# A change to a kernel

A Trainium2 kernel in Tile. Each change is traced through the code before it is run; then its result is given, and at the end why.

## The inputs

From the reference program:

~~~python
D_MODEL = 1024
BATCH = 1
SEQ = 256
DEPTH = 1
DEC_BATCH = 1
DEC_SEQ = 256
PAST_LEN = 128
GRID_W = 64
NA_HEADS = 16
NA_HEAD_DIM = 64
NA_WIDTH = NA_HEADS * NA_HEAD_DIM
WIN_R = 8
WIN_C = 16
QCB = WIN_C
KCB = 2 * WIN_C
NCB = GRID_W // QCB
SSD_EXPAND = 2
D_INNER = SSD_EXPAND * D_MODEL
SSD_HEAD_DIM = 64
SSD_HEADS = D_INNER // SSD_HEAD_DIM
SSD_GROUPS = 8
SSD_STATE = 128
SSD_CONV = 5
SSD_CHUNK = 128
CONV_CH = D_INNER + 2 * SSD_GROUPS * SSD_STATE
MEM_TOKENS = 256
MEM_HEADS = 4
MEM_HEAD_DIM = 256
MEM_WIDTH = MEM_HEADS * MEM_HEAD_DIM
N_BRANCH = 3
D_FF = 2816
IN_SIZES = (NA_WIDTH, NA_WIDTH, NA_WIDTH, MEM_WIDTH, D_INNER, CONV_CH, 2 * SSD_HEADS, N_BRANCH * D_MODEL)
IN_WIDTH = 3 * NA_WIDTH + MEM_WIDTH + D_INNER + CONV_CH + 2 * SSD_HEADS + N_BRANCH * D_MODEL
RMS_EPS = 1e-6
NEG_INF = -1e30
kernel_name = 'hybrid_na_ssd_memory_encoder'
_first_inputs = setup_inputs
_narrow_inputs = setup_inputs
~~~

The reference program's inputs, by name, type and shape:

~~~text
x_prompt: float32 [1, 256, 1024]
x_sample: float32 [1, 256, 1024]
mem_prompt: float32 [1, 256, 1024]
mem_sample: float32 [1, 256, 1024]
ffn1_norm: float32 [1, 1024]
ffn1_w_gate: float32 [1, 1024, 2816]
ffn1_w_up: float32 [1, 1024, 2816]
ffn1_w_down: float32 [1, 2816, 1024]
mix_norm: float32 [1, 1024]
w_in: float32 [1, 1024, 13376]
na_q_norm: float32 [1, 64]
na_k_norm: float32 [1, 64]
na_rpb: float32 [1, 16, 15, 31]
conv_w: float32 [1, 5, 4096]
conv_b: float32 [1, 4096]
dt_bias_f: float32 [1, 32]
dt_bias_b: float32 [1, 32]
a_log_f: float32 [1, 32]
a_log_b: float32 [1, 32]
ssd_d: float32 [1, 32]
ssd_norm: float32 [1, 2048]
mem_norm: float32 [1, 1024]
w_mem_kv: float32 [1, 1024, 2048]
mem_q_norm: float32 [1, 256]
mem_k_norm: float32 [1, 256]
w_br_na: float32 [1, 1024, 1024]
w_br_ssd: float32 [1, 2048, 1024]
w_br_mem: float32 [1, 1024, 1024]
w_out: float32 [1, 1024, 1024]
ffn2_norm: float32 [1, 1024]
ffn2_w_gate: float32 [1, 1024, 2816]
ffn2_w_up: float32 [1, 1024, 2816]
ffn2_w_down: float32 [1, 2816, 1024]
~~~

## The kernel

This version passes the check below. Parts that the changes do not touch are left out, as marked.

~~~python
from collections import deque
import numpy as np
import concourse.bass as bass
from concourse import mybir
F32 = mybir.dt.float32
F32R = mybir.dt.float32r
I32 = mybir.dt.int32
AF = mybir.ActivationFunctionType
ALU = mybir.AluOpType
AX = mybir.AxisListType
PSUM = bass.MemoryType.PSUM
D = 1024
NT = 512
KD = 8
DFF = 2816
CBLOCKS = ((0, 512), (512, 512), (1024, 512), (1536, 512), (2048, 512), (2560, 256))
RING, DEPTH, WARM = 9, 8, 10
PRODUCTS = (1, 2, 5, 6, 3, 7, 4)
BANKS = {1: "A", 2: "D", 5: "C", 6: "A", 3: "C", 7: "A", 4: "A"}
EPS = 1e-6
MAGIC = float(0x5F3759DF)
NEG = -1e30
KEY0 = (0, 8, 24, 32)
STRIP0 = (16, 8, 8, 0)
COL_V, COL_QM, COL_Z, COL_X, COL_B, COL_C, COL_DT, COL_G = (
    2048, 3072, 4096, 6144, 8192, 9216, 10240, 10304)
class Item:
    def __init__(self, src, nk, m, loads, sums=()):
        self.src, self.nk, self.m, self.loads, self.sums = src, nk, m, list(loads), list(sums)
ITEMS = []
def add_item(*args, **kw):
    ITEMS.append(Item(*args, **kw))
    return len(ITEMS) - 1
def plain(mat, k0, nk, col, m):
    n = f"c{len(ITEMS)}"
    return add_item(n, nk, m, [(n, (mat, k0, nk, col, m))])
def seven(p, key, block, nh):
    out = []
    for h in range(nh):
        n = lambda b: f"gu{key}.{h}.{b}"
        blk = lambda b: block(int(b[1]) - 1, int(b[2]) - 1, h)
        loads, src, sums = {1: (["B11"], "B11", []), 2: (["B21"], "B21", []), 5: (["B12"], "B11", [("B11", "B12")]),
                            6: (["B22"], "B11", [("B11", "B22")]), 3: ([], "B22", []), 7: ([], "B12", [("B12", "B22")]),
                            4: (["B21."], "B11", [("B11", "B21.")])}[p]
        _, _, nk, _, m = blk("B11")
        it = add_item(n(src), nk, m, [(n(b), blk(b)) for b in loads], [tuple(n(b) for b in t) for t in sums])
        out.append(("gu", (*key, p, h, nh), [it]))
    return out
def make_plan():
    s = []
    def a(kind, key, mat, col, ks=((0, 8),), m=128):
        s.append((kind, key, [plain(mat, k0, nk, col, m) for k0, nk in ks]))
    def quad(kind, q, mat, col):
        for c in range(4):
            s.append((kind, (q, c), [plain(mat, 2 * c, 2, col, 512)]))
    def ffn(f):
        before = None
        for ci, (c0, w) in enumerate(CBLOCKS + ((DFF, 0),)):
            n, down = w // 256, list(range(4)) if before else []
            def next_down():
                if down:
                    mp = down.pop(0)
                    s.append(("d", (f, ci - 1, mp), [plain(f + "_w_down", before[0], before[1], 256 * mp, 256)]))
            def part(p, ci=ci, c0=c0, w=w, n=n):
                s.extend(seven(p, (f, ci), lambda i, j, h: (f + ("_w_up", "_w_gate")[j], 4 * i + 4 // n * h, 4 // n, c0, w), n))
            if f == "ffn1" and ci == 0:
                for j, mat in enumerate(("_w_up", "_w_gate")):
                    for c in range(4):
                        s.append(("pl", (f, j, c), [plain(f + mat, 2 * c, 2, c0, w)]))
            else:
                for p in PRODUCTS if w else ():
                    if p == 4 and ci == 0:
                        rest = part
                        continue
                    part(p)
                    if p == 1 and ci == 1 and f == "ffn2":
                        rest(4)
                    if p in ((5, 6, 3, 7) if n == 2 else (5, 3, 7, 4)):
                        next_down()
            for _ in range(4):
                next_down()
            before = (c0 // 128, w // 128)
    def gate(br, j):
        a("gate", (br, j), "w_in", COL_G + 1024 * ("na", "ssd", "mem").index(br) + 128 * j)
    def branch(br, j):
        a("br", (br, j), "w_br_" + br, 128 * j, ks=((0, 8), (8, 8)) if br == "ssd" else ((0, 8),))
    ffn("ffn1")
    quad("km", 0, "w_mem_kv", 0)
# ... lines 89 to 104 left out
        for i, (ct, col) in enumerate(((16 + g, COL_B + 128 * g), (24 + g, COL_C + 128 * g), (2 * g, COL_X + 256 * g),
                                       (2 * g + 1, COL_X + 256 * g + 128))):
# ... lines 107 to 120 left out
PLAN = make_plan()
CHUNKS = list(dict.fromkeys(c for it in ITEMS for _, c in it.loads))
OFFS = dict(zip(CHUNKS, np.concatenate([[0], np.cumsum([128 * nk * m for _, _, nk, _, m in CHUNKS])]).tolist()))
WTOTAL = sum(128 * nk * m for _, _, nk, _, m in CHUNKS)
USES, SPLITS = {}, {}
# ... lines 126 to 129 left out
PCOLS = {}
# ... lines 131 to 135 left out
NPAR = _n
NCONST = 128 * 9
KEEP, EARLY, PG, LEND = 6, 4, 54, 4
TEMPS = set("rw e f e2 ca cb xt yq dg jk jn pm pmT nt npT bi st qbd kT nv mq ut mr a2h a2l s1 u2 p5 up sg af sf".split())
class Layer:
    def __init__(self, tc, ctx, aps):
        self.tc, self.nc, self.a = tc, tc.nc, aps
        nc = self.nc
        self.T, self.V, self.S, self.G = nc.tensor, nc.vector, nc.scalar, nc.gpsimd
        pool = lambda name, bufs, **kw: ctx.enter_context(tc.tile_pool(name=name, bufs=bufs, **kw))
# ... lines 146 to 153 left out
        self.dr = pool("dr", 1, space=bass.MemoryType.DRAM)
# ... lines 155 to 163 left out
    def name(self, p):
        self.uid += 1
        return f"{p}{self.uid}"
    def g(self, dt=F32, p="g", shape=(128, 512)):
        pl = self.pt if p in TEMPS else self.pg
        return pl.tile(list(shape), dt, tag="g", name=self.name(p))
    def small(self, n, p="s"):
        return self.ps_.tile([128, n], F32, tag="s%d" % (8 if n <= 8 else 32), name=self.name(p))
    def bank(self, p="m"):
        pl = self.pm if p in ("m", "q", "ac") else self.pd
        return pl.tile([128, 512], F32, tag="m", name=self.name(p))
    def par(self, name, i=0, rows=slice(0, 128)):
        c = PCOLS[name] + i
        return self.params[rows, c:c + 1]
    def link(self, n=1):
        while n and self.chain:
            self.chain.popleft()()
            n -= 1
    def tt(self, out, a, b, op):
        self.V.tensor_tensor(out=out, in0=a, in1=b, op=op)
        self.link()
    def ts(self, out, a, s1, op0, s2=None, op1=None):
        if op1 is None:
            self.V.tensor_scalar(out=out, in0=a, scalar1=s1, scalar2=None, op0=op0)
        else:
            self.V.tensor_scalar(out=out, in0=a, scalar1=s1, scalar2=s2, op0=op0, op1=op1)
        self.link()
    def stt(self, out, a, s, b, op0, op1):
        self.V.scalar_tensor_tensor(out=out, in0=a, scalar=s, in1=b, op0=op0, op1=op1)
        self.link()
    def act(self, out, x, f, **kw):
        self.S.activation(out=out, in_=x, func=f, **kw)
    def sub_hi(self, lo, x, hi):
        self.tt(lo, x, hi.bitcast(F32), ALU.subtract)
    def split_tile(self, x, p):
        hi, lo = self.g(F32R, p + "h"), self.g(F32R, p + "l")
        self.S.copy(hi, x)
        self.sub_hi(lo, x, hi)
        return hi, lo
    def split_gain(self, x, gain, p):
        hi, lo = self.g(F32R, p + "h"), self.g(F32R, p + "l")
        self.act(hi, x, AF.Copy, scale=gain)
        self.stt(lo, x, gain, hi.bitcast(F32), ALU.mult, ALU.subtract)
        return hi, lo
    def rsqrt(self, src, n, inv):
        v, y, t = self.small(n, "v"), self.small(n, "y"), self.small(n, "t")
        V, add = self.V, self.chain.append
        add(lambda: V.tensor_scalar(out=v, in0=src, scalar1=inv, scalar2=EPS, op0=ALU.mult, op1=ALU.add))
        add(lambda: V.tensor_scalar(out=y.bitcast(I32), in0=v.bitcast(I32), scalar1=-0.5, scalar2=MAGIC,
                                    op0=ALU.mult, op1=ALU.add))
        for _ in range(3):
            add(lambda: V.tensor_tensor(out=t, in0=y, in1=y, op=ALU.mult))
            add(lambda: V.scalar_tensor_tensor(out=t, in0=t, scalar=-0.5, in1=v, op0=ALU.mult, op1=ALU.mult))
            add(lambda: V.scalar_tensor_tensor(out=y, in0=t, scalar=1.5, in1=y, op0=ALU.add, op1=ALU.mult))
        return y
    def fetch(self, upto):
        while self.n_made <= min(upto, len(ITEMS) - 1):
            for n, chunk in ITEMS[self.n_made].loads[self.n_part:]:
                if len(self.live) + self.lent >= RING:
                    return
                self.live[n] = t = self.pf.tile([128, 1024], F32, tag="raw", name=self.name("wr"))
                size = chunk[2] * chunk[4]
                src = self.a["w"][OFFS[chunk]:OFFS[chunk] + 128 * size].rearrange("(p n) -> p n", p=128)
                self.nc.sync.dma_start(out=t[:, :size], in_=src)
                self.n_part += 1
            self.n_made, self.n_part = self.n_made + 1, 0
    def drop(self, n):
        self.left[n] -= 1
        if not self.left[n]:
            del self.live[n]
    def sums(self, upto):
        while self.n_sum <= min(upto, len(ITEMS) - 1):
            it = ITEMS[self.n_sum]
            if it.sums:
                self.fetch(self.n_sum)
            for d, x in it.sums:
                assert all(j < self.n_split or j >= self.n_sum for j in SPLITS[d])
                d, v = (self.live[z][:, :it.nk * it.m] for z in (d, x))
                self.tt(d, d, v, ALU.add)
                self.drop(x)
            self.n_sum += 1
    def ahead(self, ci):
        for i in range(self.n_split, min(ci + 3, len(ITEMS))):
# ... lines 247 to 251 left out
            hi = self.pw.tile([128, 1024], F32R, tag="hi", name=self.name("wh"))
            lo = self.pw.tile([128, 1024], F32R, tag="lo", name=self.name("wl"))
            self.S.copy(hi[:, :n], t[:, :n])
            self.tt(lo[:, :n], t[:, :n], hi[:, :n].bitcast(F32), ALU.subtract)
            self.drop(it.src)
            v = lambda z: z[:, :n].rearrange("p (k m) -> p k m", k=it.nk)
            self.split[i] = (v(hi), v(lo))
            self.n_split = i + 1
    def later(self, key, gen, need=()):
        self.queue.append((key, gen, need, self.n_slot))
    def step(self):
        for item in list(self.active) + [None] * self.width:
            if item is None:
# ... lines 265 to 269 left out
                item = self.queue.popleft()
                self.active.append(item)
            try:
                next(item[1])
# ... lines 274 to 276 left out
    def require(self, *keys):
        while not all(k in self.done for k in keys):
            if self.pending:
                self.evacuate()
            self.n_slot += 1
            self.step()
    def evacuate(self):
        p, self.pending = self.pending, []
        for f in p:
            f()
    def run(self):
        self.setup()
        for kind, key, items in PLAN:
# ... lines 290 to 294 left out
            if evac:
                self.pending.append(evac)
            self.step()
            if kind == "gate" and key[0] == "ssd":
                self.step()
            self.n_slot += 1
        self.evacuate()
    def setup(self):
        nc = self.nc
        self.consts = self.pc.tile([128, NCONST], F32, name="consts")
        self.params = self.pc.tile([128, NPAR], F32, name="params")
        dma = nc.sync.dma_start
        self.x = [self.g(p="x") for _ in range(KD)]
        self.warm()
        dma(out=self.params[:, :32], in_=self.a["params"][:, :32])
        for c in range(4):
            for k in (2 * c, 2 * c + 1):
                dma(out=self.x[k], in_=self.a["xT"][:, k, :])
            self.fetch(c)
        dma(out=self.consts[:, :256], in_=self.a["consts"][:, :256])
        self.fetch(6)
        dma(out=self.params[:, 32:], in_=self.a["params"][:, 32:])
        dma(out=self.consts[:, 256:], in_=self.a["consts"][:, 256:])
        c = lambda i, n=1: self.consts[:, 128 * i:128 * (i + n)]
        self.ident, self.ones, self.gele, self.lege = c(0), c(1), c(3, 2), c(6, 2)
        self.tri = (c(2, 2), c(4, 2))
        self.namask = c(8).rearrange("p (n k) -> p n k", n=4)
        self.lots = self.pc.tile([128, 4, 64], F32, name="lots")
        self.half = self.pc.tile([128, 32], F32, name="half")
        self.merged, self.gus = [None] * 8, {}
        self.oraw = {}
        self.o = {}
        self.scr_x = self.dr.tile([KD, 128, NT], F32, name="scr_x")
        self.scr_v = self.dr.tile([NT, D], F32, name="scr_v")
        self.scr_r = self.dr.tile([2, 32, 2, 256], F32, name="scr_r")
        self.scr_o = self.dr.tile([16, 128, NT], F32, name="scr_o")
        self.xs_start("ffn1")
        for k in range(KD):
            if k < 4:
                self.factor_x(1, k, k, 0)
                self.factor_x(0, k, k, 1)
            else:
                self.factor_x(2, k - 4, k, 0)
                self.factor_x(4, k - 4, k, 1)
            if k % 2 and k < 5:
                self.ahead(k // 2 - 2)
        for k in range(4):
            self.later(("X", "ffn1", k), self.t_x(k))
        self.later(("R", "ffn1"), self.t_squares())
        c0 = PCOLS["sn"]
        self.ts(self.half, self.params[:, c0:c0 + 32], 0.5, ALU.mult)
    def warm(self):
        z = self.g(p="af")
        self.G.memset(z, 0.0)
        ps = self.bank("wm")
        for _ in range(WARM):
            self.T.matmul(ps[:, :256], z[:, :128], z[:, :256], start=True, stop=True)
    def xs_start(self, which):
        self.acc, self.gname = None, which
        self.xs = {p: [None, None] for p in (0, *PRODUCTS)}
        self.rf = self.pc.tile([128, 8], F32, name="rf" + which)
    def sq_tile(self, x):
        q = self.g(p="sq")
        self.act(q, x, AF.Square)
        if self.acc is None:
            self.acc = q
        else:
            self.tt(self.acc, self.acc, q, ALU.add)
    def factor(self, p, k):
        if k % 2 == 0:
            n = "a2" if p == 0 else "s"
            self.xs[p][k // 2] = (self.g(F32R, n + "h"), self.g(F32R, n + "l"))
        return (z[:, k % 2 * 256:k % 2 * 256 + 256] for z in self.xs[p][k // 2])
    def factor_x(self, p, k, kt, r):
        hi, lo = self.factor(p, k)
        v, g = self.x[kt][:, 256 * r:256 * r + 256], self.par(self.gname, kt)
        self.act(hi, v, AF.Copy, scale=g)
        self.stt(lo, v, g, hi.bitcast(F32), ALU.mult, ALU.subtract)
    def t_x(self, k):
        gain = lambda k: self.par(self.gname, k)
        half = lambda z: z[:, k % 2 * 256:k % 2 * 256 + 256]
        if k % 2 == 0:
            self.sf = [self.g(p="sf") for _ in range(3)]
        s5, s2, s7 = self.sf
        a1 = self.g(p="af")
        self.act(a1, self.x[k], AF.Copy, scale=gain(k))
        self.stt(half(s5), self.x[k + 4][:, 256:], gain(k + 4), a1[:, 256:], ALU.mult, ALU.subtract)
        self.stt(half(s2), half(s5), -1.0, a1[:, :256], ALU.mult, ALU.subtract)
        self.tt(half(s7), a1[:, :256], a1[:, 256:], ALU.subtract)
        if k % 2 == 0:
            return
# ... lines 386 to 389 left out
        for kk in (k - 1, k):
            v = s2[:, kk % 2 * 256:kk % 2 * 256 + 256]
            self.stt(v, self.x[kk + 4][:, :256], gain(kk + 4), v, ALU.mult, ALU.add)
        hi, lo = self.g(F32R, "sh"), self.g(F32R, "sl")
        self.act(hi, s2, AF.Copy, scale=-1.0)
        self.stt(lo, s2, -1.0, hi.bitcast(F32), ALU.mult, ALU.subtract)
        self.xs[3][k // 2] = (hi, lo)
        self.xs[7][k // 2] = self.split_tile(s7, "s")
    def t_squares(self):
        for k in range(KD):
            self.sq_tile(self.x[k])
            if k % 2:
                yield
        yield from self.t_r(self.acc)
    def t_r(self, acc):
        r = self.rsqrt(self.rows_to_cols(acc)[:, 0:4], 4, 1.0 / D)
        self.link(99)
        self.V.tensor_copy(self.rf[:, :4], r)
        self.ts(self.rf[:, 4:], r, -1.0, ALU.mult)
        self.acc = None
        return
        yield
    def rows_to_cols(self, *accs):
        ps = self.bank("sum")
        for t in range(4):
            for i, acc in enumerate(accs):
                self.T.matmul(ps[:, t:t + 1], acc[:, t * 128:(t + 1) * 128], self.ones[:, 0:1],
                              start=i == 0, stop=i == len(accs) - 1)
        return ps
    def spread(self, col):
        dg = self.g(p="dg")
        for t in range(4):
            self.chain.append(lambda t=t: self.V.tensor_scalar(
                out=dg[:, t * 128:(t + 1) * 128], in0=self.ident, scalar1=col[:, t:t + 1], scalar2=None, op0=ALU.mult))
        return dg
    def spread_mm(self, dg):
        self.link(99)
        ps = self.bank("R")
        for t in range(4):
            s = slice(t * 128, (t + 1) * 128)
            self.T.matmul(ps[:, s], self.ones, dg[:, s], start=True, stop=True)
        return ps
    def t_R(self, acc):
        ps = self.rows_to_cols(acc)
        dg = self.spread(self.rsqrt(ps[:, 0:4], 4, 1.0 / D))
        yield
        ps = self.spread_mm(dg)
        self.R = self.g(p="R")
        self.V.tensor_copy(self.R, ps)
    def unit(self, cis, xs, m=128, bank="m", c0=0, keep=False):
        ps = self.bank(bank)
        n = sum(ITEMS[c].nk for c in cis)
# ... lines 442 to 477 left out
        _, c = key
# ... lines 479 to 519 left out
        def evac():
            for t in range(4):
                if j == 0:
                    o["up", t] = self.g(p="up")
                    self.S.copy(o["up", t], qb[t])
                    continue
                y = o["sg", t // 2, t % 2] = self.g(p="sg")
                self.act(y, qb[t], AF.Silu, scale=self.rf[:, t:t + 1])
                self.stt(y, o.pop(("up", t)), self.rf[:, t:t + 1], y, ALU.mult, ALU.mult)
            if j == 1:
                self.active.append((("h", f, 0), self.t_h(o, 512), (), 0))
        return evac
    def pre_gu(self, key):
        f, ci, p, h, nh = key
        if p == 1 and h == 0:
            if ci == 0:
                self.evacuate()
                self.merged = [None] * 8
            self.gus[ci] = ({}, {})
        self.acc_ps = self.gus[ci][0]
        if p == 5 and h == 0 and ci < 2:
            self.require(*[("X", f, k) for k in range(4)], ("R", f))
# ... lines 542 to 545 left out
        ps = self.product(p, h, nh, cis, w)
# ... lines 547 to 575 left out
    def t_h(self, o, w):
        out = []
        for c in range(w // 128):
            ps = self.bank("hT")
            for r in range(2):
                for t in range(2):
                    self.T.transpose(ps[:, (2 * r + t) * 128:(2 * r + t + 1) * 128],
                                     o["sg", r, t][:, c * 128:(c + 1) * 128], self.ident)
            out.append(self.split_tile(ps, "h"))
            if c % 2 and c < w // 128 - 1:
                yield
        self.h = out
    def pre_d(self, key):
        f, ci, mp = key
        if mp == 0:
            self.require(("h", f, ci))
            if f == "ffn1" and ci == len(CBLOCKS) - 2:
                self.later("mem", self.t_mem())
    def do_d(self, key, cis):
        f, ci, mp = key
        ps = [self.unit(cis, self.h, bank="d", c0=128 * i, keep=i == 0) for i in range(2)]
        end = ci == len(CBLOCKS) - 1
        def evac():
            for i in range(2):
                m = 2 * mp + i
                x = self.x[m]
                self.stt(x, ps[i], 0.5, x, ALU.mult, ALU.add)
                if end and f == "ffn1":
                    self.sq_tile(x)
                    if m == 7:
                        self.later("u", self.t_u(self.acc))
                elif end:
                    self.nc.sync.dma_start(out=self.a["out"][m], in_=x)
        return evac
    def t_mem(self):
# ... lines 611 to 626 left out
        ps = self.rows_to_cols(acc)
        y = self.rsqrt(ps[:, 0:4], 4, 1.0 / D)
        self.link(99)
        self.rm = self.pc.tile([128, 4], F32, name="rm")
        self.V.tensor_copy(self.rm, y)
    def t_u(self, acc):
        yield from self.t_R(acc)
        yield
        self.u = []
        for k in range(KD):
            t = self.g(p="ut")
            self.stt(t, self.x[k], self.par("mix", k), self.R, ALU.mult, ALU.mult)
            self.u.append(self.split_tile(t, "u"))
            self.nc.sync.dma_start(out=self.scr_x[k], in_=self.x[k])
            if k % 2:
                yield
        self.x = None
    def pre_km(self, key):
        self.require("mem")
# ... lines 646 to 650 left out
        def evac():
            raw = []
            for t in range(4):
                r = self.g(p="kr")
                if t % 2:
                    self.act(r, qb[t], AF.Copy, scale=self.rm[:, t:t + 1])
                else:
                    self.ts(r, qb[t], self.rm[:, t:t + 1], ALU.mult)
                raw.append(r)
            self.later(("km", q), self.t_qkm(raw, "mkn", self.o.setdefault("km", {}), q))
# ... lines 661 to 665 left out
        def evac():
            for t in range(4):
                r = self.g(p="vm")
                if t % 2:
                    self.act(r, qb[t], AF.Copy, scale=self.rm[:, t:t + 1])
                else:
                    self.ts(r, qb[t], self.rm[:, t:t + 1], ALU.mult)
                self.o[("vm", key[0], t)] = r
        evac()
    def pre_dt(self, key):
        self.require("u")
    def do_qm(self, key, cis):
# ... lines 678 to 681 left out
        def evac():
            raw = []
            for t in range(4):
                r = self.g(p="qr")
                (self.S.copy if t % 2 else self.V.tensor_copy)(r, qb[t])
                raw.append(r)
            self.later(("qm", q), self.t_qkm(raw, "mqn", self.o.setdefault("qm", {}), q))
            for h in (2 * q, 2 * q + 1):
                for b in range(2):
                    self.later(("am", h, b), self.t_am(h, b), (("qm", q), ("km", q)))
        evac()
    def t_qkm(self, raw, gain, dst, q):
        ss = self.small(8, "ss")
        for t in range(4):
# ... lines 696 to 716 left out
    def t_am(self, h, b):
        qT, kT = self.o["qm"], self.o["km"]
        bs = slice(b * 256, (b + 1) * 256)
        ps = self.bank("am")
# ... lines 721 to 725 left out
        mx, nm, sm, rc = (self.small(2, "mx") for _ in range(4))
        self.V.tensor_reduce(out=mx, in_=ps.rearrange("p (q k) -> p q k", q=2), op=ALU.max, axis=AX.X)
# ... lines 728 to 738 left out
        ps = self.bank("amT")
        for kt in range(2):
            for qt in range(2):
                self.T.transpose(ps[:, kt * 256 + qt * 128:kt * 256 + (qt + 1) * 128],
                                 p[:, qt * 256 + kt * 128:qt * 256 + (kt + 1) * 128], self.ident)
        pT = self.g(p="pmT")
        self.S.copy(pT, ps)
        yield
        ps = self.bank("amo")
        for ct in range(2):
            c0 = (h % 2) * 256 + ct * 128
            for kt in range(2):
                self.T.matmul(ps[:, ct * 256:(ct + 1) * 256], self.o[("vm", h // 2, 2 * b + kt)][:, c0:c0 + 128],
                              pT[:, kt * 256:(kt + 1) * 256], start=kt == 0, stop=kt == 1)
        for ct in range(2):
            k = ("om", 2 * h + ct)
            if k not in self.o:
                self.o[k] = (self.g(F32R, "omh"), self.g(F32R, "oml"))
            hi, lo = self.o[k]
            v = ps[:, ct * 256:(ct + 1) * 256]
            self.S.copy(hi[:, bs], v)
            self.sub_hi(lo[:, bs], v, hi[:, bs])
    def do_v(self, key, cis):
        qb = self.quad(key, cis, self.u)
        if qb is None:
            return None
        q = key[0]
        def evac():
            for t in range(4):
                r = self.g(p="vr")
                (self.S.copy if t % 2 else self.V.tensor_copy)(r, qb[t])
                self.nc.sync.dma_start(out=self.scr_v[t * 128:(t + 1) * 128, q * 512:(q + 1) * 512], in_=r)
        evac()
    def do_q(self, key, cis, which="q"):
# ... lines 773 to 776 left out
        def evac():
            raw = []
            for t in range(4):
                r = self.g(p=which + "r")
                (self.S.copy if t % 2 else self.V.tensor_copy)(r, qb[t])
                raw.append(r)
            self.o[(which, q)] = raw
            self.later((which, q), self.t_qkn(raw))
            if which == "k":
                for pr in range(4 * q, 4 * q + 4):
                    self.later(("na", pr), self.t_na(pr), (("q", q), ("k", q)))
        evac()
    def do_k(self, key, cis):
        return self.do_q(key, cis, "k")
    def t_qkn(self, raw):
        ss = self.small(32, "ns")
        for t in range(4):
            j = self.g(p="jn")
            self.act(j, raw[t], AF.Square)
            self.V.tensor_reduce(out=ss[:, 8 * t:8 * t + 8], in_=j.rearrange("p (h d) -> p h d", h=8), op=ALU.add, axis=AX.X)
        r = self.rsqrt(ss, 32, 1.0 / 64)
        yield
        self.link(99)
        for t in range(4):
            v = raw[t].rearrange("p (h d) -> p h d", h=8)
            self.tt(v, v, r[:, 8 * t:8 * t + 8].unsqueeze(2).to_broadcast([128, 8, 64]), ALU.mult)
    def t_na(self, pr):
        V, S, T = self.V, self.S, self.T
        hf, lp = divmod(pr, 4)
        vt = [self.g(p="nv").rearrange("p (n c) -> p n c", n=4) for _ in range(2)]
        sv = self.scr_v
        for b in range(2):
            for n in range(4):
                src = bass.AP(sv.tensor, sv.offset + (b * 256 + KEY0[n]) * D + pr * 128, [[64 * D, 4], [D, 32], [1, 128]])
                self.nc.sync.dma_start(out=vt[b][:, n, :], in_=src)
        st = self.g(p="st")
        self.nc.sync.dma_start(out=st[:, :192], in_=self.a["strip"][pr])
        qbd = [self.g(p="qbd") for _ in range(2)]
        for z in qbd:
            self.G.memset(z, 0.0)
        cs = slice(lp * 128, (lp + 1) * 128)
        ps = self.bank("qT")
        for t in range(4):
            T.transpose(ps[:, t * 128:(t + 1) * 128], self.o[("q", hf)][t][:, cs], self.ident)
        pv = ps.rearrange("p (b r n c) -> p b n r c", b=2, r=4, n=4)
        for b in range(2):
            qv = qbd[b].rearrange("p (n h r c) -> p n h r c", n=4, h=2, r=4)
            for h in range(2):
                rows = slice(64 * h, 64 * h + 64)
                self.ts(qv[rows, :, h, :, :], pv[rows, b], self.par("qn", 0, rows), ALU.mult)
        yield
        ps = self.bank("kT")
        for t in range(4):
            T.transpose(ps[:, t * 128:(t + 1) * 128], self.o[("k", hf)][t][:, cs], self.ident)
        kT = self.g(p="kT")
        self.act(kT, ps, AF.Copy, scale=self.par("kn"))
        bias = self.g(p="bi")
        bv = bias.rearrange("p (n r k) -> p n r k", n=4, r=4)
        sv4 = st[:, :192].rearrange("p (r k) -> p r k", r=4)
        for n in range(4):
            self.tt(bv[:, n], sv4[:, :, STRIP0[n]:STRIP0[n] + 32],
                    self.namask[:, n:n + 1, :].to_broadcast([128, 4, 32]), ALU.add)
        yield
        if pr < LEND:
            self.lent += 1
            on = self.pf.tile([128, 1024], F32R, tag="raw", name=self.name("on"))
            hi, lo = on[:, :512], on[:, 512:]
        else:
            hi, lo = self.g(F32R, "onh"), self.g(F32R, "onl")
        self.o[("on", pr)] = (hi, lo)
        for b in range(2):
            ps = self.bank("ns")
            q4 = qbd[b].rearrange("p (n q) -> p n q", n=4)
            kv = kT[:, b * 256:(b + 1) * 256].rearrange("p (r k) -> p r k", r=4)
            for n in range(4):
                T.matmul(ps[:, n * 128:(n + 1) * 128].rearrange("p (r k) -> p r k", r=4), q4[:, n, :],
                         kv[:, :, KEY0[n]:KEY0[n] + 32], start=True, stop=True)
            t_ = self.g(p="nt")
            self.stt(t_, ps, 0.125, bias, ALU.mult, ALU.add)
            mx, sm, rc = (self.small(4, "nm") for _ in range(3))
            V.tensor_reduce(out=mx, in_=t_.rearrange("p (n k) -> p n k", n=4), op=ALU.max, axis=AX.X, negate=True)
            for n in range(4):
                v = t_[:, n * 128:(n + 1) * 128]
                self.act(v, v, AF.Exp, bias=mx[:, n:n + 1], accum_out=sm[:, n:n + 1])
            yield
            V.reciprocal(rc, sm)
            for n in range(4):
                v = t_[:, n * 128:(n + 1) * 128]
                self.ts(v, v, rc[:, n:n + 1], ALU.mult)
            yield
            ps = self.bank("nT")
            for n in range(4):
                T.transpose(ps[:, n * 128:(n + 1) * 128], t_[:, n * 128:(n + 1) * 128], self.ident)
            pT = self.g(p="npT")
            S.copy(pT, ps)
            yield
            ps = self.bank("no")
            for n in range(4):
                T.matmul(ps[:, n * 128:(n + 1) * 128], vt[b][:, n, :], pT[:, n * 128:(n + 1) * 128], start=True, stop=True)
            for h in range(2):
                rows = slice(64 * h, 64 * h + 64)
                ov = ps[rows].rearrange("p (n h q) -> p n h q", n=4, h=2)[:, :, h, :].rearrange("p n (r c) -> p n r c", r=4)
                dst = lambda z: z[rows, b * 256:(b + 1) * 256].rearrange("p (r n c) -> p n r c", r=4, n=4)
                S.copy(dst(hi), ov)
                self.tt(dst(lo), ov, dst(hi).bitcast(F32), ALU.subtract)
            if b == 0:
                yield
    def do_gate(self, key, cis):
        br, j = key
        if key == ("ssd", 0):
            self.os, self.width = {}, 4
            for g in range(EARLY):
                self.later(("os", g), self.t_os(g), (("ssd", g),))
        ps = self.unit(cis, self.u)
        def evac():
            t = self.g(p="tg")
            self.act(t, ps, AF.Tanh, scale=0.5)
            self.o[("gate", br, j)] = t
        return evac
    def pre_br(self, key):
        br, j = key
        if j:
            return
        if br == "mem":
            self.require(*[("am", h, b) for h in range(4) for b in range(2)])
            self.xo = [self.o.pop(("om", k)) for k in range(8)]
        elif br == "na":
            self.require(*[("na", p) for p in range(8)])
            self.xo = [self.o.pop(("on", k)) for k in range(8)]
        else:
            self.evacuate()
            self.u = None
# ... lines 909 to 912 left out
    def do_br(self, key, cis):
        br, j = key
        if key == ("ssd", 4):
            self.x = []
            for k in range(KD):
                t = self.g(p="x2")
                self.nc.sync.dma_start(out=t, in_=self.scr_x[k])
                self.x.append(t)
        ps = self.unit(cis, self.xo)
        def evac():
            t = self.o.pop(("gate", br, j))
            if br == "mem":
                self.merged[j] = self.g(p="mg")
                self.stt(self.merged[j], t, 1.0, ps, ALU.add, ALU.mult)
                return
            self.stt(t, t, 1.0, ps, ALU.add, ALU.mult)
            m = self.merged[j]
            self.tt(m, m, t, ALU.add)
            if key == ("na", 7):
                self.lent = 0
# ... lines 933 to 935 left out
    def pre_wo(self, m):
        if m == 0:
            self.evacuate()
            self.xo = self.os = None
            self.xs_start("ffn2")
    def do_wo(self, m, cis):
        ps = self.unit(cis, self.merged)
        def evac():
            self.stt(self.x[m], ps, 0.5, self.x[m], ALU.mult, ALU.add)
            if m < 4:
                self.factor_x(1, m, m, 0)
            else:
                self.factor_x(2, m - 4, m, 0)
                self.later(("X", "ffn2", m - 4), self.t_x(m - 4))
                self.factor_x(4, m - 4, m, 1)
            self.sq_tile(self.x[m])
            if m == 7:
                self.later(("R", "ffn2"), self.t_r(self.acc))
        return evac
    def do_dt(self, key, cis):
        ps = self.unit(cis, self.u, m=64)
        def evac():
            self.later("dt", self.t_dt(ps))
        return evac
    def t_dt(self, ps):
        V, S, T = self.V, self.S, self.T
# ... lines 962 to 984 left out
        ps = self.bank("dtT")
# ... lines 986 to 989 left out
        tk = self.pc.tile([128, 4, 128], F32, name="tokd")
# ... lines 991 to 1005 left out
        ps = self.bank("loc")
        pv = ps[:, :256].rearrange("p (t c) -> p t c", t=4)
# ... lines 1008 to 1014 left out
        ps = self.unit(cis, self.u)
# ... lines 1016 to 1032 left out
    def do_z(self, key, cis):
        g, i = key
        ps = self.unit(cis, self.u)
        def evac():
            t = self.g(p="zt")
            self.act(t, ps, AF.Tanh, scale=0.5)
            self.stt(t, t, 1.0, ps, ALU.add, ALU.mult)
            self.o[("z", g, i)] = t
        return evac
    def rows(self, g, i, b, hp):
        t = self.g(p="rw")
        sr = self.scr_r
        src = bass.AP(sr.tensor, sr.offset + (b * 32 + 4 * g + 2 * i + hp) * 512, [[0, 128], [1, 512]])
        self.nc.sync.dma_start(out=t, in_=src)
        return t.rearrange("p (d l) -> p d l", d=2)
    def t_ssd(self, g):
        V, S, T = self.V, self.S, self.T
        order = [(0, 0), (0, 1), (1, 0), (1, 1)]
        heads = [(i, b, hp) for i, b in order for hp in range(2)]
        rw = {n: self.rows(g, *heads[n]) for n in range(2)}
# ... lines 1053 to 1055 left out
        for i in range(2):
# ... lines 1057 to 1060 left out
            x = self.g(p="xt")
            S.copy(x, ps)
            xt.append(x)
        yield
        ca, cb = [], self.g(p="cb").rearrange("p (b c l) -> p b c l", b=2, c=2)
        two = lambda m: m.rearrange("p (c l) -> p c l", c=2)
        for b in range(2):
            ps = self.bank("CB")
            for st in range(2):
                T.matmul(ps[:, st * 256:(st + 1) * 256], bm[:, b * 256 + st * 128:b * 256 + (st + 1) * 128],
                         cm[:, b * 256:(b + 1) * 256], start=True, stop=True)
            pv = ps.rearrange("p (k l) -> p k l", k=4)
            c = self.g(p="ca").rearrange("p (k l) -> p k l", k=4)
            self.stt(c[:, 0:4:3, :], pv[:, 0:4:3, :], 0.125, two(self.lege), ALU.mult, ALU.mult)
            self.stt(cb[:, b], pv[:, 0:4:3, :], 0.125, two(self.gele), ALU.mult, ALU.mult)
            self.act(c[:, 1:3, :], pv[:, 1:3, :], AF.Copy, scale=0.125)
            ca.append(c)
        yield
        e2s = {}
        def first(r, i, b, hp):
            if hp == 0:
                e2s[i, b] = self.g(p="e2").rearrange("p (h k l) -> p h k l", h=2, k=2)
            e2 = e2s[i, b] if hp == 0 else e2s.pop((i, b))
            h = 4 * g + 2 * i + hp
            t0, t1 = 2 * b, 2 * b + 1
            dt = lambda t, d: self.tok[:, t, 32 * d + h:32 * d + h + 1]
            lc = lambda t, d: self.lots[:, t, 32 * d + h:32 * d + h + 1]
            e = self.g(p="e").rearrange("p (k l) -> p k l", k=4)
            rf, rb = r[:, 0, :], r[:, 1, :]
            neg = lambda out, x, bias: self.act(out, x, AF.Relu, scale=-1.0, bias=bias)
            neg(e[:, 0:2], rf, lc(t0, 0))
            neg(e[:, 2:4], rb, lc(t1, 1))
            neg(e2[:, hp, 0], rb[:, :128], lc(t0, 1))
            neg(e2[:, hp, 1], rf[:, 128:], lc(t1, 0))
            self.act(e, e, AF.Exp, scale=-1.0)
            self.act(e2[:, hp], e2[:, hp], AF.Exp, scale=-1.0)
            ops = ((e[:, 0:2], dt(t0, 0), ca[b][:, 0:2]), (e[:, 2:4], dt(t1, 1), ca[b][:, 2:4]),
                   (e2[:, hp, 0], dt(t0, 1), cb[:, b, 0]), (e2[:, hp, 1], dt(t1, 0), cb[:, b, 1]))
            return e, e2[:, hp], ops
        def second(e, e2, ops):
            for x, d, c in ops:
                self.stt(x, x, d, c, ALU.mult, ALU.mult)
            self.tt(e[:, 0:4:3], e[:, 0:4:3], e2, ALU.add)
        ws, y = {}, []
        yb = None
        for n in range(10):
            if n < 6:
                rw[n + 2] = self.rows(g, *heads[n + 2])
            if n >= 3 and n % 2:
                i, b, _ = heads[n - 3]
                w = [ws.pop(n - 3), ws.pop(n - 2)]
                if b == 0:
                    yb = self.bank("y")
                for st in range(2):
                    for hp in range(2):
                        T.matmul(yb[64 * hp:64 * hp + 64, b * 256:(b + 1) * 256],
                                 xt[i][:, (2 * b + st) * 128 + 64 * hp:(2 * b + st) * 128 + 64 * hp + 64],
                                 w[hp][0][:, 2 * st:2 * st + 2, :], start=st == 0, stop=st == 1)
            if 1 <= n < 9:
                second(*ws[n - 1])
            if n < 8:
                ws[n] = first(rw.pop(n), *heads[n])
            if n in (5, 9):
                v = xs[i]
                c = 16 + 2 * g + i
                self.stt(v, v, self.half[:, c:c + 1], yb, ALU.mult, ALU.add)
                self.tt(v, v, self.o.pop(("z", g, i)), ALU.mult)
                q = self.g(p="yq")
                self.act(q, v, AF.Square)
                y.append(q)
            yield
        self.tt(y[0], y[0], y[1], ALU.add)
        ps = self.rows_to_cols(y[0])
        dg = self.spread(self.rsqrt(ps[:, 0:4], 4, 1.0 / 1024))
        yield
        ps = self.spread_mm(dg)
        for i in range(2):
            v = xs[i]
            self.stt(v, v, self.half[:, 2 * g + i:2 * g + i + 1], ps, ALU.mult, ALU.mult)
            if g < KEEP:
                self.nc.sync.dma_start(out=self.scr_o[2 * g + i], in_=v)
            else:
                self.oraw[2 * g + i] = v
    def t_os(self, g):
        for k in (2 * g, 2 * g + 1):
            t = self.oraw.pop(k, None)
            if t is None:
                t = self.g(p="or")
                self.nc.sync.dma_start(out=t, in_=self.scr_o[k])
            self.os[k] = self.split_tile(t, "os")
        return
        yield
def layer_kernel(tc, aps):
    from contextlib import ExitStack
    with ExitStack() as ctx:
        lay = Layer(tc, ctx, aps)
        if True:
            lay.run()
def layout(inp):
    f = lambda n: np.asarray(inp[n], dtype=np.float32)
    mats = {n: f(n)[0] for n in ("ffn1_w_gate", "ffn1_w_up", "ffn1_w_down", "w_in", "w_mem_kv", "w_br_na", "w_br_ssd",
                                 "w_br_mem", "w_out", "ffn2_w_gate", "ffn2_w_up", "ffn2_w_down")}
    w = np.empty((WTOTAL,), np.float32)
    for (mat, k0, nk, col, m), o0 in OFFS.items():
        blk = mats[mat][k0 * 128:(k0 + nk) * 128, col:col + m].reshape(nk, 128, m)
        w[o0:o0 + 128 * nk * m].reshape(128, nk, m)[:] = blk.transpose(1, 0, 2)
    def chan(a, b):
        t = np.concatenate([f(a)[0], f(b)[0]], axis=0).T
        return np.ascontiguousarray(t.reshape(KD, 128, NT).transpose(1, 0, 2))
    p = np.zeros((128, NPAR), np.float32)
    def put(name, arr):
        p[:arr.shape[0], PCOLS[name]:PCOLS[name] + arr.shape[1]] = arr
    cols = lambda v: v.reshape(-1, 128).T
    put("ffn1", cols(f("ffn1_norm")[0]))
    put("mix", cols(f("mix_norm")[0]))
    put("mem", cols(f("mem_norm")[0]))
    put("ffn2", cols(f("ffn2_norm")[0]))
    put("cw", f("conv_w")[0].reshape(5, 32, 128).transpose(2, 1, 0).reshape(128, 160))
    put("cb", cols(f("conv_b")[0]))
    put("qn", np.tile(f("na_q_norm")[0], 2)[:, None])
    put("kn", np.tile(f("na_k_norm")[0], 2)[:, None])
    put("mqn", cols(f("mem_q_norm")[0]))
    put("mkn", cols(f("mem_k_norm")[0]))
    put("sn", cols(f("ssd_norm")[0]))
    put("dd", cols(np.repeat(f("ssd_d")[0], 64)))
    put("dtb", np.concatenate([f("dt_bias_f")[0], f("dt_bias_b")[0]])[:, None])
    put("al", np.concatenate([f("a_log_f")[0], f("a_log_b")[0]])[:, None])
    i = np.arange(128)
    c = np.zeros((128, NCONST), np.float32)
    j, l = i[:, None], i[None]
    tri = [j == l, np.ones((128, 128)), -1.0 * (j > l), j >= l, j <= l, -1.0 * (j < l), j <= l, j >= l]
    for k, t in enumerate(tri):
        c[:, 128 * k:128 * (k + 1)] = t
    n, kc = np.arange(4), np.arange(32)
    qcol = n[None, :] * 16 + (i % 16)[:, None]
    kcol = np.array(KEY0)[:, None] + kc[None]
    start = np.clip(qcol - 8, 0, 48)
    ok = (kcol[None] >= start[:, :, None]) & (kcol[None] < start[:, :, None] + 16)
    c[:, 1024:1152] = np.where(ok, 0.0, NEG).reshape(128, 128)
    rpb = f("na_rpb")[0]
    h = i // 64
    r = i // 16 % 4
    rel = np.clip(np.arange(48)[None] - (i % 16)[:, None] - 1, 0, 30)
    row = np.arange(4)[None] - r[:, None] + 7
    strip = np.stack([rpb[(2 * pr + h)[:, None, None], row[:, :, None], rel[:, None, :]] for pr in range(8)])
    return {"w": w, "xT": chan("x_prompt", "x_sample"), "memT": chan("mem_prompt", "mem_sample"), "params": p,
            "consts": c, "strip": np.ascontiguousarray(strip.reshape(8, 128, 192))}
def build(arrays):
    import concourse.bacc as bacc
    import concourse.tile as tile
    nc = bacc.Bacc("TRN2", target_bir_lowering=False, num_devices=1, dynamic_dma_scratch_size=1024)
    aps = {n: nc.dram_tensor("in_" + n, a.shape, F32, kind="ExternalInput").ap() for n, a in arrays.items()}
    aps["out"] = nc.dram_tensor("out_0", (KD, 128, NT), F32, kind="ExternalOutput").ap()
    with tile.TileContext(nc) as tc:
        layer_kernel(tc, aps)
    return nc
def kernel(**inputs):
    from concourse.bass_utils import run_bass_kernel_spmd as run
    arrays = layout(inputs)
    nc = build(arrays)
    r = run(nc, [{"in_" + n: a for n, a in arrays.items()}], core_ids=[0])
    y = np.asarray(r.results[0]["out_0"]).reshape(D, NT)
    t = np.ascontiguousarray(y.T)
    return t[None, :256].copy(), t[None, 256:].copy()
~~~

## The check

Each version is built for the chip and then run in the instruction-level simulator with its race detector on. The run must end, and the outputs must be finite and agree with the reference within bounds. A version can fail by a data race, a semaphore race, a deadlock, NaN or inf, wrong values, a read of memory that it has not written, or a refusal by the build. The simulator fills memory that was never written with NaN and refuses most reads of bytes that still belong to an earlier tile. Tile gives a tile its slot at its first write; tiles of one tag take their slots in the order in which the code first writes them, while other ready work may be reordered; a deadlock over slots is found when the kernel is built.

## Change 1, to the kernel above

~~~diff
--- before.py
+++ after.py
@@ -14,7 +14,7 @@
 KD = 8
 DFF = 2816
 CBLOCKS = ((0, 512), (512, 512), (1024, 512), (1536, 512), (2048, 512), (2560, 256))
-RING, DEPTH, WARM = 9, 8, 10
+RING, DEPTH, WARM = 9, 8, 18
 PRODUCTS = (1, 2, 5, 6, 3, 7, 4)
 BANKS = {1: "A", 2: "D", 5: "C", 6: "A", 3: "C", 7: "A", 4: "A"}
 EPS = 1e-6
@@ -318,7 +318,7 @@
         c = lambda i, n=1: self.consts[:, 128 * i:128 * (i + n)]
         self.ident, self.ones, self.gele, self.lege = c(0), c(1), c(3, 2), c(6, 2)
         self.tri = (c(2, 2), c(4, 2))
-        self.namask = c(8).rearrange("p (n k) -> p n k", n=4)
+        self.namask = c(8)[:, :64].rearrange("p (n k) -> p n k", n=2)
         self.lots = self.pc.tile([128, 4, 64], F32, name="lots")
         self.half = self.pc.tile([128, 32], F32, name="half")
         self.merged, self.gus = [None] * 8, {}
@@ -327,6 +327,7 @@
         self.scr_x = self.dr.tile([KD, 128, NT], F32, name="scr_x")
         self.scr_v = self.dr.tile([NT, D], F32, name="scr_v")
         self.scr_r = self.dr.tile([2, 32, 2, 256], F32, name="scr_r")
+        self.scr_n = self.dr.tile([8, 4, 128], F32, name="scr_n")
         self.scr_o = self.dr.tile([16, 128, NT], F32, name="scr_o")
         self.xs_start("ffn1")
         for k in range(KD):
@@ -346,6 +347,7 @@
     def warm(self):
         z = self.g(p="af")
         self.G.memset(z, 0.0)
+        self.act(z[:, :1], z[:, 1:2], AF.Copy)
         ps = self.bank("wm")
         for _ in range(WARM):
             self.T.matmul(ps[:, :256], z[:, :128], z[:, :256], start=True, stop=True)
@@ -809,33 +811,25 @@
             for n in range(4):
                 src = bass.AP(sv.tensor, sv.offset + (b * 256 + KEY0[n]) * D + pr * 128, [[64 * D, 4], [D, 32], [1, 128]])
                 self.nc.sync.dma_start(out=vt[b][:, n, :], in_=src)
-        st = self.g(p="st")
-        self.nc.sync.dma_start(out=st[:, :192], in_=self.a["strip"][pr])
-        qbd = [self.g(p="qbd") for _ in range(2)]
-        for z in qbd:
-            self.G.memset(z, 0.0)
+        bias = self.g(p="bi")
+        self.nc.sync.dma_start(out=bias, in_=self.a["strip"][pr])
         cs = slice(lp * 128, (lp + 1) * 128)
         ps = self.bank("qT")
         for t in range(4):
             T.transpose(ps[:, t * 128:(t + 1) * 128], self.o[("q", hf)][t][:, cs], self.ident)
         pv = ps.rearrange("p (b r n c) -> p b n r c", b=2, r=4, n=4)
+        qT = self.g(p="qbd")
         for b in range(2):
-            qv = qbd[b].rearrange("p (n h r c) -> p n h r c", n=4, h=2, r=4)
-            for h in range(2):
-                rows = slice(64 * h, 64 * h + 64)
-                self.ts(qv[rows, :, h, :, :], pv[rows, b], self.par("qn", 0, rows), ALU.mult)
+            self.ts(qT[:, b * 256:(b + 1) * 256].rearrange("p (n r c) -> p n r c", n=4, r=4), pv[:, b], self.par("qn"), ALU.mult)
         yield
         ps = self.bank("kT")
         for t in range(4):
             T.transpose(ps[:, t * 128:(t + 1) * 128], self.o[("k", hf)][t][:, cs], self.ident)
         kT = self.g(p="kT")
         self.act(kT, ps, AF.Copy, scale=self.par("kn"))
-        bias = self.g(p="bi")
-        bv = bias.rearrange("p (n r k) -> p n r k", n=4, r=4)
-        sv4 = st[:, :192].rearrange("p (r k) -> p r k", r=4)
-        for n in range(4):
-            self.tt(bv[:, n], sv4[:, :, STRIP0[n]:STRIP0[n] + 32],
-                    self.namask[:, n:n + 1, :].to_broadcast([128, 4, 32]), ALU.add)
+        for h in range(2):
+            bv = bias[:, h * 256:(h + 1) * 256].rearrange("p (n r k) -> p n r k", n=2, r=4)
+            self.tt(bv, bv, self.namask.unsqueeze(2).to_broadcast([128, 2, 4, 32]), ALU.add)
         yield
         if pr < LEND:
             self.lent += 1
@@ -844,43 +838,56 @@
         else:
             hi, lo = self.g(F32R, "onh"), self.g(F32R, "onl")
         self.o[("on", pr)] = (hi, lo)
+        ps = [self.bank("ns") for _ in range(2)]
         for b in range(2):
-            ps = self.bank("ns")
-            q4 = qbd[b].rearrange("p (n q) -> p n q", n=4)
             kv = kT[:, b * 256:(b + 1) * 256].rearrange("p (r k) -> p r k", r=4)
             for n in range(4):
-                T.matmul(ps[:, n * 128:(n + 1) * 128].rearrange("p (r k) -> p r k", r=4), q4[:, n, :],
-                         kv[:, :, KEY0[n]:KEY0[n] + 32], start=True, stop=True)
-            t_ = self.g(p="nt")
-            self.stt(t_, ps, 0.125, bias, ALU.mult, ALU.add)
-            mx, sm, rc = (self.small(4, "nm") for _ in range(3))
-            V.tensor_reduce(out=mx, in_=t_.rearrange("p (n k) -> p n k", n=4), op=ALU.max, axis=AX.X, negate=True)
+                g, c0 = n % 2, b * 256 + n // 2 * 128
+                for h in range(2):
+                    rows = slice(64 * h, 64 * h + 64)
+                    T.matmul(ps[h][64 * g:64 * g + 64, c0:c0 + 128].rearrange("p (r k) -> p r k", r=4),
+                             qT[rows, b * 256 + n * 64:b * 256 + n * 64 + 64], kv[rows, :, KEY0[n]:KEY0[n] + 32],
+                             start=True, stop=True)
+        t_ = [self.g(p="nt") for _ in range(2)]
+        sm = [self.small(4, "nm") for _ in range(2)]
+        for h in range(2):
+            two = lambda z: z.rearrange("p (b k) -> p b k", b=2)
+            self.stt(two(t_[h]), two(ps[h]), 0.125,
+                     bias[:, h * 256:(h + 1) * 256].unsqueeze(1).to_broadcast([128, 2, 256]), ALU.mult, ALU.add)
+            mx = self.small(4, "nm")
+            V.tensor_reduce(out=mx, in_=t_[h].rearrange("p (n k) -> p n k", n=4), op=ALU.max, axis=AX.X, negate=True)
             for n in range(4):
-                v = t_[:, n * 128:(n + 1) * 128]
-                self.act(v, v, AF.Exp, bias=mx[:, n:n + 1], accum_out=sm[:, n:n + 1])
-            yield
-            V.reciprocal(rc, sm)
+                v = t_[h][:, n * 128:(n + 1) * 128]
+                self.act(v, v, AF.Exp, bias=mx[:, n:n + 1], accum_out=sm[h][:, n:n + 1])
+        yield
+        for h in range(2):
+            rc = self.small(4, "nm")
+            V.reciprocal(rc, sm[h])
             for n in range(4):
-                v = t_[:, n * 128:(n + 1) * 128]
+                v = t_[h][:, n * 128:(n + 1) * 128]
                 self.ts(v, v, rc[:, n:n + 1], ALU.mult)
-            yield
-            ps = self.bank("nT")
+        yield
+        pT = []
+        for h in range(2):
+            p = self.bank("nT")
             for n in range(4):
-                T.transpose(ps[:, n * 128:(n + 1) * 128], t_[:, n * 128:(n + 1) * 128], self.ident)
-            pT = self.g(p="npT")
-            S.copy(pT, ps)
-            yield
-            ps = self.bank("no")
+                T.transpose(p[:, n * 128:(n + 1) * 128], t_[h][:, n * 128:(n + 1) * 128], self.ident)
+            t = self.g(p="npT")
+            S.copy(t, p)
+            pT.append(t)
+        yield
+        ps = self.bank("no")
+        for b in range(2):
             for n in range(4):
-                T.matmul(ps[:, n * 128:(n + 1) * 128], vt[b][:, n, :], pT[:, n * 128:(n + 1) * 128], start=True, stop=True)
-            for h in range(2):
-                rows = slice(64 * h, 64 * h + 64)
-                ov = ps[rows].rearrange("p (n h q) -> p n h q", n=4, h=2)[:, :, h, :].rearrange("p n (r c) -> p n r c", r=4)
-                dst = lambda z: z[rows, b * 256:(b + 1) * 256].rearrange("p (r n c) -> p n r c", r=4, n=4)
-                S.copy(dst(hi), ov)
-                self.tt(dst(lo), ov, dst(hi).bitcast(F32), ALU.subtract)
-            if b == 0:
-                yield
+                c0 = b * 256 + n * 64
+                for h in range(2):
+                    T.matmul(ps[64 * h:64 * h + 64, c0:c0 + 64], vt[b][:, n, 64 * h:64 * h + 64], pT[h][:, c0:c0 + 64],
+                             start=True, stop=True)
+        for b in range(2):
+            ov = ps[:, b * 256:(b + 1) * 256].rearrange("p (n r c) -> p n r c", n=4, r=4)
+            dst = lambda z: z[:, b * 256:(b + 1) * 256].rearrange("p (r n c) -> p n r c", r=4, n=4)
+            S.copy(dst(hi), ov)
+            self.tt(dst(lo), ov, dst(hi).bitcast(F32), ALU.subtract)
     def do_gate(self, key, cis):
         br, j = key
         if key == ("ssd", 0):
@@ -1130,10 +1137,20 @@
                 y.append(q)
             yield
         self.tt(y[0], y[0], y[1], ALU.add)
-        ps = self.rows_to_cols(y[0])
-        dg = self.spread(self.rsqrt(ps[:, 0:4], 4, 1.0 / 1024))
-        yield
-        ps = self.spread_mm(dg)
+        r = self.rsqrt(self.rows_to_cols(y[0])[:, 0:4], 4, 1.0 / 1024)
+        if g < KEEP:
+            yield
+            self.link(99)
+            self.nc.sync.dma_start(out=self.scr_n[g].rearrange("t p -> p t"), in_=r)
+            ps = self.g(p="rw")
+            sn = self.scr_n
+            self.nc.sync.dma_start(out=ps, in_=bass.AP(sn.tensor, sn.offset + g * 512, [[0, 128], [1, 512]]))
+            yield
+            yield
+        else:
+            dg = self.spread(r)
+            yield
+            ps = self.spread_mm(dg)
         for i in range(2):
             v = xs[i]
             self.stt(v, v, self.half[:, 2 * g + i:2 * g + i + 1], ps, ALU.mult, ALU.mult)
@@ -1193,18 +1210,21 @@
         c[:, 128 * k:128 * (k + 1)] = t
     n, kc = np.arange(4), np.arange(32)
     qcol = n[None, :] * 16 + (i % 16)[:, None]
+    start = np.clip(qcol - 8, 0, 48)
     kcol = np.array(KEY0)[:, None] + kc[None]
-    start = np.clip(qcol - 8, 0, 48)
     ok = (kcol[None] >= start[:, :, None]) & (kcol[None] < start[:, :, None] + 16)
-    c[:, 1024:1152] = np.where(ok, 0.0, NEG).reshape(128, 128)
+    gh = np.arange(2)[:, None] + 2 * np.arange(2)[None]
+    mask = np.where(ok, 0.0, NEG).reshape(2, 64, 4, 32)
+    c[:, 1024:1088] = np.concatenate([mask[g][:, gh[g]] for g in range(2)]).reshape(128, 64)
     rpb = f("na_rpb")[0]
-    h = i // 64
     r = i // 16 % 4
-    rel = np.clip(np.arange(48)[None] - (i % 16)[:, None] - 1, 0, 30)
+    col = np.array(STRIP0)[gh][:, :, None] + kc - np.zeros((1, 1, 1), int)
+    rel = np.clip(col[i // 64] - (i % 16)[:, None, None] - 1, 0, 30)
     row = np.arange(4)[None] - r[:, None] + 7
-    strip = np.stack([rpb[(2 * pr + h)[:, None, None], row[:, :, None], rel[:, None, :]] for pr in range(8)])
+    strip = np.stack([rpb[hd][row[:, None, :, None], rel[:, :, None, :]].reshape(128, 256) for hd in range(16)])
+    strip = strip.reshape(8, 2, 128, 256).transpose(0, 2, 1, 3)
     return {"w": w, "xT": chan("x_prompt", "x_sample"), "memT": chan("mem_prompt", "mem_sample"), "params": p,
-            "consts": c, "strip": np.ascontiguousarray(strip.reshape(8, 128, 192))}
+            "consts": c, "strip": np.ascontiguousarray(strip.reshape(8, 128, 512))}
 def build(arrays):
     import concourse.bacc as bacc
     import concourse.tile as tile
~~~

### Trace

1. The hunks, in order.
- `WARM` 10 to 18: more matmuls into the `wm` bank.
- `namask`: a view of the first 64 columns of `c(8)`, shape [128, 2, 32].
- `scr_n`: new DRAM tile [8, 4, 128].
- `warm`: a ScalarE copy inside `z`.
- `t_na`, first part: `bias` is loaded from `strip[pr]`; one `qT` replaces two zeroed `qbd` tiles; the mask is added in place.
- `t_na`, second part: two `ns` banks, one per head; lists `t_`, `sm`, `pT`; one `no` bank.
- `t_ssd` tail: for `g < KEEP`, `r` goes through `scr_n[g]` and returns broadcast into an `rw` tile.
- `layout`: new mask, `rel`, and `strip` of shape (8, 128, 512).

2. Warm-up. `self.act(z[:, :1], z[:, 1:2], AF.Copy)` reads column 1, written by `self.G.memset(z, 0.0)`, and writes column 0. The 18 matmuls each carry `start=True, stop=True`. Column 0 stays zero.

3. Score layout. `qT` column is b*256 + n*64 + r*16 + c, partition h*64 + d. Both b trips together write all 512 columns. With `g, c0 = n % 2, b * 256 + n // 2 * 128`: b=0, n=0 gives partitions 0:64, columns 0:128; n=1 gives 64:128, 0:128; n=2 gives 0:64, 128:256; b=1, n=3 gives 64:128, 384:512. Each `ps[h]` is fully written, and block n = g + 2j sits at partition half g, column block j.

4. Does the row split collide in PSUM? Head h reads `rows = slice(64 * h, 64 * h + 64)` in both operands, so the heads are different row tiles. The Trainium skill, "PSUM — Partial Sum Buffer", states that different row tiles may not access one bank at once, while column tiles may. `ps = [self.bank("ns") for _ in range(2)]` with `ps[h]` gives each row tile its own bank. Inside one bank only g varies, a column tile. Every matmul is its own group, so cleared bits lose no partial sum.

5. Mask and bias. `gh[g][j] = g + 2j`. `mask[g][:, gh[g]]` is (64, 2, 32), and `ok` depends on `i % 16` only, so partition half g holds blocks g and g+2. `col[i // 64]` is (128, 2, 32) with value STRIP0[g+2j] + k. The old index was strip column STRIP0[n] + k, minus c, minus 1, clipped: the same number. For partition 70 (g=1, r=0, c=6), j=1, k=10: n=3, col=10, rel=3, and the old code gives 0+10-6-1=3. `rpb[hd][...]` broadcasts to (128, 2, 4, 32), order (j, r, k), which matches `bv` and the (r k) score columns. After `transpose(0, 2, 1, 3)` head 2pr+h lies at columns h*256. The broadcast over b in the `stt` lines up with `two(ps[h])`.

6. Softmax. Block index n in `t_[h]` is now 2b + j; each 128-column block of a partition is one query's whole key window. `mx`, `sm[h]` and `rc` are [128, 4] and are written before they are read. Tag `s8` holds `sm[0]`, `sm[1]` and up to two more tiles; its pool size is in `__init__`, which is left out.

7. Is the transposed probability matched with the right V block? The transpose of block 2b + j puts keys on partitions and the old partitions (g, r, c) on columns: column b*256 + j*128 + g*64 + q. The last matmul reads `pT[h][:, c0:c0 + 64]` with `c0 = b * 256 + n * 64`, so n = 2j + g. Step 3 gave n = g + 2j. For n=1: j=0, g=1, columns 64:128; for n=2: j=1, g=0, columns 128:192. The two agree. `vt[b][:, n, 64 * h:64 * h + 64]` selects head h and lands on partitions 64h. K is 128, so only column tiles share the `no` bank. `ov` is (n r c) and `dst` reorders into (r n c), as the token order requires.

8. Bank demand. `t_na` now takes two `ns` banks, both read before the next `yield`; each `nT` bank is copied in the same section. No bank crosses a yield. Temporary tiles: `st` and one `qbd` go, one more `nt` and one more `npT` are live at once. The pool sizes are in `__init__`, left out.

9. `t_ssd`, order of writes to `r`. `rsqrt` queues its instructions on `self.chain`; `self.link(99)` traces them all before the store reads `r`. The `sum` bank is read by the first queued instruction, at the latest at that line. The load covers `g * 512` to `g * 512 + 512` of `sn.tensor`, exactly `scr_n[g]`: g=0 gives 0:512, g=5 gives 2560:3072, inside 4096 elements. Flat index t*128 + p is token order, matching the columns of `v`. The load follows the store on the same tile, so the read-after-write is traced. The final `stt` takes two SBUF inputs, both from partition 0.

10. Is the store's operand legal? The destination is `self.scr_n[g].rearrange("t p -> p t")`, shape [128, 4], pattern [[1, 128], [128, 4]]. The last dimension steps 128 elements. The source `r` is [128, 4] with 16 contiguous bytes per partition. Each contiguous run on the DRAM side is one fp32, 4 bytes. The Trainium skill, "DMA: Bandwidth & Descriptors", states that a strided last dimension lowers to one descriptor per element and that the last dimension should be made contiguous. Here that is 512 descriptors of 4 bytes, 32 per engine, far under the 65,535 limit, so no hang follows from the count. Every other printed DMA ends in a unit step: `[1, 128]` for `vt`, `[1, 512]` in `rows`, whole rows for `scr_x`, `scr_o`, half rows for `scr_v`. This call is the only printed one that breaks the rule, and it passes no argument besides `out` and `in_`. The write of `scr_r` is not among the printed lines. The skill gives the rule and the cost; it does not say whether `dma_start` rejects such a pattern. The call is traced for g=0 on every build, since 0 < `KEEP` = 6.

11. Weighing. Steps 3 to 7 find the attention rewrite consistent in indices and banks, and step 9 finds the round trip right in values and order. Two risks remain, both at build time. The element-wise store of step 10 is met in every build and goes against a stated DMA rule. A slot deadlock from step 6 or 8 is only possible, and would show later, at scheduling. If the store is accepted, the version should pass. The forecast is a refusal by the build at the `scr_n[g]` store, held with moderate confidence.

Verdict before the run: the build refuses it (chance of passing: 35 in 100).

### Result

The version passed the check.

## Why change 1 passed

A near version failed with a data race:

~~~text
PsumBankConflict: PSUM bank conflict (core 0): PE WRITE(ns1055_5387) and the earlier PE WRITE(ns1055_5387) both use PSUM bank 7, partitions 0-31, and nothing orders them: the earlier instruction is PE instruction #2967 and engine PE is only synchronized with PE instructions through #2934. PSUM collision: two Tensor Engine matmuls from different row tiles (stationary operands at SBUF partitions 0 and 64, tiling mode 64x64) write the same PSUM bank quadrant (partitions 0-63 and 0-63) without ordering. The PE array runs different row tiles of one tiling mode concurrently; on trn2 this is NRT error 1004 (PSUM_COLLISION) at 4 or more fp32 columns per matmul and silently wrong sums at 1-2 columns. [cut]
~~~

From that version to this one (the hunks that bear on the fault; 4 others are left out):

~~~diff
--- before.py
+++ after.py
@@ -842,43 +839,54 @@
             hi, lo = self.g(F32R, "onh"), self.g(F32R, "onl")
         self.o[("on", pr)] = (hi, lo)
+        ps = [self.bank("ns") for _ in range(2)]
         for b in range(2):
-            ps = self.bank("ns")
             kv = kT[:, b * 256:(b + 1) * 256].rearrange("p (r k) -> p r k", r=4)
-            for n, h in ((0, 0), (0, 1), (1, 1), (1, 0), (2, 0), (2, 1), (3, 1), (3, 0)):
-                g, rows = (n + h) % 2, slice(64 * h, 64 * h + 64)
-                T.matmul(ps[64 * g:64 * g + 64, n * 128:(n + 1) * 128].rearrange("p (r k) -> p r k", r=4),
-                         qT[rows, b * 256 + n * 64:b * 256 + n * 64 + 64], kv[rows, :, KEY0[n]:KEY0[n] + 32],
-                         start=True, stop=True)
-            t_ = self.g(p="nt")
-            self.stt(t_, ps, 0.125, bias, ALU.mult, ALU.add)
-            mx, sm, rc = (self.small(4, "nm") for _ in range(3))
-            V.tensor_reduce(out=mx, in_=t_.rearrange("p (n k) -> p n k", n=4), op=ALU.max, axis=AX.X, negate=True)
             for n in range(4):
-                v = t_[:, n * 128:(n + 1) * 128]
-                self.act(v, v, AF.Exp, bias=mx[:, n:n + 1], accum_out=sm[:, n:n + 1])
-            yield
-            V.reciprocal(rc, sm)
+                g, c0 = n % 2, b * 256 + n // 2 * 128
+                for h in range(2):
+                    rows = slice(64 * h, 64 * h + 64)
+                    T.matmul(ps[h][64 * g:64 * g + 64, c0:c0 + 128].rearrange("p (r k) -> p r k", r=4),
+                             qT[rows, b * 256 + n * 64:b * 256 + n * 64 + 64], kv[rows, :, KEY0[n]:KEY0[n] + 32],
+                             start=True, stop=True)
+        t_ = [self.g(p="nt") for _ in range(2)]
+        sm = [self.small(4, "nm") for _ in range(2)]
+        for h in range(2):
+            two = lambda z: z.rearrange("p (b k) -> p b k", b=2)
+            self.stt(two(t_[h]), two(ps[h]), 0.125,
+                     bias[:, h * 256:(h + 1) * 256].unsqueeze(1).to_broadcast([128, 2, 256]), ALU.mult, ALU.add)
+            mx = self.small(4, "nm")
+            V.tensor_reduce(out=mx, in_=t_[h].rearrange("p (n k) -> p n k", n=4), op=ALU.max, axis=AX.X, negate=True)
             for n in range(4):
-                v = t_[:, n * 128:(n + 1) * 128]
+                v = t_[h][:, n * 128:(n + 1) * 128]
+                self.act(v, v, AF.Exp, bias=mx[:, n:n + 1], accum_out=sm[h][:, n:n + 1])
+        yield
+        for h in range(2):
+            rc = self.small(4, "nm")
+            V.reciprocal(rc, sm[h])
+            for n in range(4):
+                v = t_[h][:, n * 128:(n + 1) * 128]
                 self.ts(v, v, rc[:, n:n + 1], ALU.mult)
-            yield
-            ps = self.bank("nT")
+        yield
+        pT = []
+        for h in range(2):
+            p = self.bank("nT")
             for n in range(4):
-                T.transpose(ps[:, n * 128:(n + 1) * 128], t_[:, n * 128:(n + 1) * 128], self.ident)
-            pT = self.g(p="npT")
-            S.copy(pT, ps)
-            yield
-            ps = self.bank("no")
+                T.transpose(p[:, n * 128:(n + 1) * 128], t_[h][:, n * 128:(n + 1) * 128], self.ident)
+            t = self.g(p="npT")
+            S.copy(t, p)
+            pT.append(t)
+        yield
+        ps = self.bank("no")
+        for b in range(2):
             for n in range(4):
+                c0 = b * 256 + n * 64
                 for h in range(2):
-                    c0 = n * 128 + (n + h) % 2 * 64
-                    T.matmul(ps[64 * h:64 * h + 64, n * 64:(n + 1) * 64], vt[b][:, n, 64 * h:64 * h + 64], pT[:, c0:c0 + 64],
+                    T.matmul(ps[64 * h:64 * h + 64, c0:c0 + 64], vt[b][:, n, 64 * h:64 * h + 64], pT[h][:, c0:c0 + 64],
                              start=True, stop=True)
-            ov = ps[:, :256].rearrange("p (n r c) -> p n r c", n=4, r=4)
+        for b in range(2):
+            ov = ps[:, b * 256:(b + 1) * 256].rearrange("p (n r c) -> p n r c", n=4, r=4)
             dst = lambda z: z[:, b * 256:(b + 1) * 256].rearrange("p (r n c) -> p n r c", r=4, n=4)
             S.copy(dst(hi), ov)
             self.tt(dst(lo), ov, dst(hi).bitcast(F32), ALU.subtract)
-            if b == 0:
-                yield
     def do_gate(self, key, cis):
         br, j = key
~~~

The riskiest place is the score matmul in `t_na`. Head h reads `qT[rows, ...]` and `kv[rows, ...]` from partition 64h, so the two heads are different row tiles. The deciding rule stands in the Trainium skill, "PSUM — Partial Sum Buffer": different row tiles may not write one bank at the same time, while different column tiles may share a bank on disjoint partitions. The near version's message reports the row-tile half of it, for one bank quadrant.

The near version took one `ps = self.bank("ns")` per b and chose `g = (n + h) % 2`. With (n, h) = (0, 0) and (1, 1), both heads land on partitions 0-63 of that bank. The message shows this: one tile `ns1055_5387`, stationary operands at partitions 0 and 64, output partitions 0-63 twice. It does not name n; those two are likely the pair. Disjoint columns did not help.

Here `ps = [self.bank("ns") for _ in range(2)]` with `ps[h][64 * g:64 * g + 64, c0:c0 + 128]` gives each head its own bank, and inside a bank only the column tile g varies. The kernel before the change was safe because `q4[:, n, :]` spanned all 128 partitions, with zero blocks. The `no` matmuls also contract over 128 partitions. Nothing here was run on a chip.

The trace in hindsight. Step 10 raised the doubt and step 11 turned it into the forecast. Step 10 concedes that the skill "does not say whether `dma_start` rejects such a pattern", yet step 11 says the store "goes against a stated DMA rule" and forecasts a refusal. It was assumed, unchecked, that advice about cost is a check in the build. The Trainium skill, "DMA: Bandwidth & Descriptors", says such a pattern lowers to one descriptor per element, and this store did lower; step 10's own count, 512 descriptors, about 32 per engine, is far below 65,535. `self.scr_n[g].rearrange("t p -> p t")` reorders only the DRAM side, and `r` keeps partitions in dim 0. That left "the version should pass".

Step 7 holds: step 3's n = g + 2j and its own n = 2j + g are one formula, with n=1 meaning g=1, j=0. Step 4 closed the real risk.

To carry over. When a change splits a matmul's contraction into partition halves, check that the halves do not write the same PSUM bank quadrant in one tiling mode without ordering; giving each half its own PSUM tile, as here, is one way. For a DMA between two Tile tiles, as here, with a strided last dimension on the DRAM side, count descriptors per engine against the limit instead of reading cost advice as a refusal by the build.
